# A change to a kernel

A Trainium2 kernel in Tile. Each change is traced through the code before it is run; then its result is given, and at the end why.

## The inputs

From the reference program:

~~~python
D_MODEL = 1024
BATCH = 1
SEQ = 1024
DEPTH = 1
HG_EXPAND = 128
HG_HEADS = D_MODEL // HG_EXPAND
HG_DK = HG_EXPAND
HG_DV = D_MODEL // HG_HEADS
HG_QK = HG_HEADS * HG_DK
HG_WIDTH = HG_HEADS * HG_DV
HG_CHUNK = 64
RET_HEADS = D_MODEL // 256
RET_DK = D_MODEL // RET_HEADS
RET_DV = 2 * RET_DK
RET_QK = RET_HEADS * RET_DK
RET_WIDTH = RET_HEADS * RET_DV
RET_CHUNK = 128
ROPE_BASE = 10000.0
D_FF = 4 * D_MODEL
DEEPNORM_ALPHA = (2 * DEPTH) ** 0.25
DEEPNORM_BETA = (8 * DEPTH) ** -0.25
LN_EPS = 1e-5
HEAD_NORM_EPS = 1e-6
ADA_SCALE = 0.1
IN_SIZES = (HG_QK, HG_QK, HG_WIDTH, HG_WIDTH,
            RET_QK, RET_QK, RET_WIDTH, RET_WIDTH,
            D_MODEL, D_MODEL)
IN_WIDTH = sum(IN_SIZES)
kernel_name = "hgrn2_retention_gated_hybrid_deepnorm_adaln"
_drawn_inputs = setup_inputs
def setup_inputs(seed: int = 0) -> dict:
    key = jax.random.key(seed)
    ks = jax.random.split(key, 20)
    f32 = jnp.float32
    def nrm(k, shape, scale):
        return jax.random.normal(k, shape, f32) * scale
    x = nrm(ks[0], (BATCH, SEQ, D_MODEL), 1.0)
    c = nrm(ks[1], (BATCH, D_MODEL), 1.0)
    positions = jnp.broadcast_to(jnp.arange(SEQ, dtype=jnp.int32), (BATCH, SEQ))
    lb_logits = nrm(ks[2], (DEPTH, HG_QK), 0.5)
    w_ada = nrm(ks[3], (DEPTH, D_MODEL, 6 * D_MODEL), ADA_SCALE * D_MODEL ** -0.5)
    b_ada = nrm(ks[4], (DEPTH, 6 * D_MODEL), 0.01)
    w_in = nrm(ks[5], (DEPTH, D_MODEL, IN_WIDTH), D_MODEL ** -0.5)
    w_pa = nrm(ks[6], (DEPTH, HG_WIDTH, D_MODEL), HG_WIDTH ** -0.5)
    w_pb = nrm(ks[7], (DEPTH, RET_WIDTH, D_MODEL), RET_WIDTH ** -0.5)
    w_o = nrm(ks[8], (DEPTH, D_MODEL, D_MODEL), DEEPNORM_BETA * D_MODEL ** -0.5)
    ln1_g = 1.0 + nrm(ks[9], (DEPTH, D_MODEL), 0.02)
    ln1_b = nrm(ks[10], (DEPTH, D_MODEL), 0.02)
    w_up = nrm(ks[11], (DEPTH, D_MODEL, D_FF), D_MODEL ** -0.5)
    b_up = nrm(ks[12], (DEPTH, D_FF), 0.02)
    w_down = nrm(ks[13], (DEPTH, D_FF, D_MODEL), DEEPNORM_BETA * D_FF ** -0.5)
    b_down = nrm(ks[14], (DEPTH, D_MODEL), 0.02)
    ln2_g = 1.0 + nrm(ks[15], (DEPTH, D_MODEL), 0.02)
    ln2_b = nrm(ks[16], (DEPTH, D_MODEL), 0.02)
    return {"x": x, "c": c, "positions": positions, "lb_logits": lb_logits,
            "w_ada": w_ada, "b_ada": b_ada, "w_in": w_in, "w_pa": w_pa, "w_pb": w_pb,
            "w_o": w_o, "ln1_g": ln1_g, "ln1_b": ln1_b, "w_up": w_up, "b_up": b_up,
            "w_down": w_down, "b_down": b_down, "ln2_g": ln2_g, "ln2_b": ln2_b}
def setup_inputs(seed=0):
    import zlib
    import numpy as np
    out = dict(_drawn_inputs(seed))
    spreads = {}
    factors = {'b_ada': 4.632,
     'ln1_g': 2.721,
     'ln1_b': 2.771,
     'b_up': 4.681,
     'b_down': 18.06,
     'ln2_g': 8.215,
     'ln2_b': 8.181}
    for name, (base, spread) in spreads.items():
        noise = np.random.default_rng([zlib.crc32(name.encode()), seed]).standard_normal(out[name].shape)
        drawn = base * np.exp(spread * noise) if base else spread * noise
        out[name] = __import__('jax').numpy.asarray(drawn.astype(out[name].dtype))
    for name, factor in factors.items():
        out[name] = (out[name] * factor).astype(out[name].dtype)
    return out
~~~

## The kernel

This version passes the check below. Parts that the changes do not touch are left out, as marked.

~~~python
# ... lines 1 to 5 stand in the diff
from concourse import mybir
F32 = mybir.dt.float32
F32R = mybir.dt.float32r
I32 = mybir.dt.int32
U8 = mybir.dt.uint8
AF = mybir.ActivationFunctionType
ALU = mybir.AluOpType
PSUM = bass.MemoryType.PSUM
DRAM = bass.MemoryType.DRAM
P = 128
T = 1024
D = 1024
KT = D // P
HH = 8
RH = 4
# ... lines 21 to 25 left out
C_HQ, C_HF, C_HI, C_HG = 0, 1024, 2048, 3072
C_RQ, C_RK, C_RV, C_RG = 4096, 5120, 6144, 8192
C_GA, C_GB = 10240, 11264
# ... lines 29 to 31 left out
K_ID, K_CAUSAL, K_THETA, K_VSC, K_OSC = 0, 128, 256, 257, 289
N_CONST = 321
DOWN_TAIL = 6
N_LARGE = 14
H_SIZES = (2, 8, 32)
N_MASK = P + 64 + 3 * 192
# ... lines 38 to 44 stand in the diff
    j = np.arange(P)[:, None]
    i = np.arange(P)[None, :]
# ... lines 47 to 67 left out
def weave(a, b, na, nb):
    da = db = False
    ia = ib = 0
    while not (da and db):
        if not da and (db or ia * nb <= ib * na):
            ia += 1
            da = next(a, a) is a
        elif not db:
            ib += 1
            db = next(b, b) is b
def drain(g):
    for _ in g:
        pass
# ... lines 81 to 84 left out
    def tile(self, shape, dtype=F32, **kw):
        n, size = math.prod(shape[1:]), 1 if dtype == U8 else 4
        full = -(-n * size // LINE) * LINE // size
        if full == n:
            return self.pool.tile(list(shape), dtype, **kw)
        t = self.pool.tile([shape[0], full], dtype, **kw)[:, :n]
        return t if len(shape) == 2 else t.rearrange("p (a b) -> p a b", a=shape[1])
class Trunk:
# ... lines 93 to 96 left out
        self.cb = {}
    def later(self, steps, fn):
        self.pend.append([steps, fn])
    def tick(self, flush=False):
        for p in self.pend:
            p[0] -= 1
        while self.pend and (flush or self.pend[0][0] <= 0):
            self.pend.pop(0)[1]()
    def uid(self, s):
        self.n += 1
        return f"{s}_{self.n}"
# ... lines 108 to 110 left out
    def ps(self, tag, shape=(P, 512)):
        bufs = {"d": 3, "a": 2, "b": 1, "c": 2}[tag]
        t = self.psum.tile([P, 512], F32, tag="ps_" + tag, bufs=bufs, name=self.uid("ps" + tag))
        return t[:shape[0], :shape[1]]
    def ut(self, dt=F32R, k=4):
        t = self.up.tile([P, 2048], dt, tag="U", bufs=N_LARGE, name=self.uid("U"))
        return t.rearrange("p (k t) -> p k t", k=k)
    def ublk(self, k, half):
        hi, lo = self.cb[("B11", "B12", "B21", "B22")[2 * (k // 4) + half]]
        return hi[:, k % 4], lo[:, k % 4]
    def split(self, hi, lo, src):
        self.nc.scalar.activation(hi, src, AF.Copy)
        self.nc.vector.tensor_tensor(lo, src, hi.bitcast(F32), op=ALU.subtract)
    def mm3(self, out, wh, wl, uh, ul, start, stop, more=False):
        mm = self.nc.tensor.matmul
        r = mm(out, wh, uh, start=start, stop=False, skip_group_check=more)
        mm(out, wh, ul, start=False, stop=False, skip_group_check=more)
        return r, mm(out, wl, uh, start=False, stop=stop, skip_group_check=more)
    def pieces(self, w, r0, c0):
        return [w[r0 + 512 * i:r0 + 512 * i + 512, c0:c0 + 256].rearrange("(k p) c -> p k c", p=P) for i in (0, 1)]
    def spec_T(self, w, r0, c0, key, place=("w", "w")):
        tiles = []
        for t in (0, 1):
            ops = []
            for i in (0, 1):
                src = (lambda a, t=t: a[:, :, t * P:(t + 1) * P])
                ops.append(((lambda d, i=i: d.rearrange("p (k c) -> p k c", k=8)[:, 4 * i:4 * i + 4, :]), i, src))
            tiles.append((key + (t,), place[t], ops))
        return self.pieces(w, r0, c0), tiles
    def spec_N(self, w, r0, c0, key):
        tiles = [(key + (i,), "w", [((lambda d: d.rearrange("p (k c) -> p k c", k=4)), i, (lambda a: a))]) for i in (0, 1)]
        return self.pieces(w, r0, c0), tiles
    def spec_1(self, ap, key, place="w"):
        return [ap], [(key, place, [((lambda d, a=ap: d if len(a.shape) == 2 else d.rearrange("p (k c) -> p k c", k=a.shape[1])), 0, (lambda a: a))])]
    def in_turn(self, a, b):
        (pa, ta), (pb, tb) = a, b
        tb = [(key, place, [(d, i + len(pa), s) for d, i, s in ops]) for key, place, ops in tb]
        return pa + pb, [ta[0], tb[0], ta[1], tb[1]]
    def specs_S(self, groups):
        V = self.nc.vector
        out, blocks = [], []
        for w, c0, key, inter in groups:
# ... lines 153 to 159 stand in the diff
            blocks.append({
                "A11": lambda r, blk=blk: blk(r[0], 0),
                "A12": lambda r, blk=blk: blk(r[1], 0),
                "A22": lambda r, blk=blk: blk(r[1], 1),
                "S1": lambda r, blk=blk, both=both: both("S1", blk(r[0], 1), blk(r[1], 1), ALU.add),
                "S2": lambda r, blk=blk, both=both, st=st: both("S2", st["S1"], blk(r[0], 0), ALU.subtract),
                "S3": lambda r, blk=blk, both=both: both("S3", blk(r[0], 0), blk(r[0], 1), ALU.subtract),
                "S4": lambda r, blk=blk, both=both, st=st: both("S4", blk(r[1], 0), st["S2"], ALU.subtract)})
        for g, (w, c0, key, inter) in enumerate(groups):
            tiles = [(key + ("A12",), "s", blocks[0]["A12"])] if g == 0 else []
            for b in ("A11", "S1", "S2", "S4", "S3"):
                tiles.append((key + (b,), "s", blocks[g][b]))
            out.append((self.pieces(w, 0, c0), tiles))
            tail = [(key + ("A22",), "s", blocks[g]["A22"])]
            if g + 1 < len(groups):
                nk = groups[g + 1][2]
# ... lines 176 to 184 stand in the diff
                if pcs in ("next", "here"):
                    b = base + (2 if pcs == "next" else 0)
# ... lines 187 to 195 stand in the diff
        self.w_phase = 0
        self.w_next = self.w_split = self.w_load = 0
# ... lines 198 to 203 left out
        t = self.wr.tile([P, 1024], F32, tag="raw", bufs=4, name=self.uid("raw"))
# ... lines 205 to 207 left out
    def _split_to(self, n):
        while self.w_split < min(n, len(self.w_tiles)):
            phase, key, place, ops, ids = self.w_tiles[self.w_split]
            if phase > self.w_phase:
                return
            self._load_to(max(ids) + 3)
            raws = [self.w_raw[i] for i in ids]
            if place == "raw":
                self.w_done[self.w_split] = raws
# ... lines 217 to 225 stand in the diff
            if place == "U":
                t = self.ut(k=2)
                hi, lo = t[:, 0], t[:, 1]
            else:
                hi = self.wp.tile([P, 1024], F32R, tag="wh", bufs=3, name=self.uid("wh"))
                lo = self.wp.tile([P, 1024], F32R, tag="wl", bufs=3, name=self.uid("wl"))
# ... lines 232 to 235 left out
    def W(self, key, k=8, ahead=2):
        assert self.w_tiles[self.w_next][1] == key, (self.w_tiles[self.w_next][1], key)
        place = self.w_tiles[self.w_next][2]
        self._split_to(self.w_next + 1 + ahead)
        r = self.w_done.pop(self.w_next)
        self.w_next += 1
        if place in ("raw", "s"):
            return r
        hi, lo = r
        v = (lambda x: x.rearrange("p (k c) -> p k c", k=k))
        return v(hi), v(lo)
    def dense_T(self, wh, wl, half, rhs=None, tag="d"):
        rhs = rhs or self.ublk
        pd = self.ps(tag)
# ... lines 250 to 254 left out
        hi, lo = self.ut(), self.ut()
        self.cb[name] = (hi, lo)
# ... lines 257 to 260 left out
        V = self.nc.vector
# ... lines 262 to 273 left out
        t4 = tp.tile([P, 4, 512], F32, tag="tf", bufs=1, name=self.uid("tf"))
# ... lines 275 to 280 left out
        wh, wl = self.W(key + (name,), ahead=4)
        uh, ul = self.cb[cb]
# ... lines 283 to 286 left out
    def keep(self, src):
        t = self.et()
        self.nc.scalar.activation(t, src, AF.Copy)
        return t
    def seven(self, groups):
        V = self.nc.vector
        Z = self.ps("c")
        self.product(Z, groups[0][0], "A12", "B21", True)
        for g, (key, use) in enumerate(groups):
            def put(m, half, bank, kept):
                t = self.et()
                V.tensor_tensor(t, bank, kept, op=ALU.add)
                use(m, half, t, False)
# ... lines 300 to 303 left out
            Y = self.ps("a")
# ... lines 305 to 308 left out
            x2 = self.keep(X)
            self.product(Y, key, "S4", "B22", False)
            put(0, 1, Y, x2)
            yield
            self.product(X, key, "S3", "T3", False)
            put(1, 1, X, x3)
            if g + 1 < len(groups):
                Z = self.ps("c")
                self.product(Z, groups[g + 1][0], "A12", "B21", True)
# ... lines 318 to 323 stand in the diff
        self.cst = cp.tile([P, N_CONST], F32, name="cst")
        crow = self.st.tile([8, P], F32, name="crow")
        nc.scalar.dma_start(crow, i["c"].rearrange("o (k p) -> (o k) p", p=P))
        nc.sync.dma_start(self.cst, i["k_const"])
        rows = self.st.tile([P, P], F32, name="rows")
# ... lines 329 to 333 left out
        self.ident = self.cst[:, K_ID:K_ID + P]
# ... lines 335 to 340 left out
        pc = self.ps("c", (P, 8))
        nc.tensor.transpose(pc, crow, self.ident[:8, :8])
        nc.vector.tensor_copy(c, pc)
        sg = self.small[:, 24:32]
        nc.scalar.activation(sg, c, AF.Sigmoid)
        self.cond = self.small[:, 32:40]
        nc.vector.tensor_tensor(self.cond, c, sg, op=ALU.mult)
# ... lines 348 to 351 left out
        nc, cp = self.nc, self.cp
        pc = self.ps("c", (P, P))
# ... lines 354 to 356 left out
        nc, cp = self.nc, self.cp
# ... lines 358 to 369 left out
        sc = self.cond[:, k:k + 1]
# ... lines 371 to 378 left out
        c0 = sec * 8 + k0
# ... lines 380 to 383 left out
        st = self.st
# ... lines 385 to 417 left out
            accs = [st.tile([P, nk * P], F32, tag="acc", bufs=4, name=self.uid("acc")) for _ in ws]
# ... lines 419 to 426 left out
        where = {k0 + j: (gi, j) for gi, (k0, nk) in enumerate(groups) for j in range(nk)}
# ... lines 428 to 444 left out
        banks = [[self.ps("d"), self.ps("d")], [self.ps("d"), self.ps("a")], [self.ps("a"), self.ps("b")]]
# ... lines 446 to 462 left out
        for j, ((wh, wl), bk) in enumerate(zip(wt, banks)):
# ... lines 464 to 469 left out
    def start_end(self, banks, combos):
# ... lines 471 to 478 left out
                sg = self.wp.tile([P, 512], F32, tag="gate", bufs=2, name=self.uid("gate"))
                nc.scalar.activation(sg, banks[m][hf], AF.Sigmoid)
                nc.gpsimd.dma_start(self.gb_d[m][:, hf * 512:hf * 512 + 512], sg)
        drain(combos)
# ... lines 483 to 491 left out
    def use_turned(self, dst):
        kept = {}
        def use(m, half, src, bank):
# ... lines 495 to 499 left out
            pe, po = kept[half], src
# ... lines 501 to 510 left out
        return use
    def reload(self):
        t = self.ut(F32)
        self.nc.sync.dma_start(t.rearrange("p k t -> p (k t)"), self.b12_d)
        yield from self.combine("B12", t)
    def h_dense(self, p):
# ... lines 517 to 523 stand in the diff
        nc = self.nc
        h = 2 * p + hd
        s = self.hst[p][hd]
        wh, wl = self.W((what, p, hd))
        if what == "hq":
            s["q"] = self.hq[hd]
# ... lines 530 to 532 left out
        for hf in (0, 1):
            sl = slice(hf * 512, hf * 512 + 512)
            pd = self.dense_T(wh, wl, hf)
            if what == "hf":
                nc.scalar.activation(s["f"][:, sl], pd, AF.Sigmoid)
                nc.scalar.activation(s["k"][:, sl], pd, AF.Sigmoid, scale=-1.0)
                nc.scalar.activation(s["f"][:, sl], s["f"][:, sl], AF.Identity,
                                     scale=self.omlb[:, h:h + 1], bias=self.lb[:, h:h + 1])
                nc.vector.tensor_scalar(s["k"][:, sl], s["k"][:, sl], self.omlb[:, h:h + 1], None, op0=ALU.mult)
            else:
                sg = self.hp.tile([P, 512], F32, tag="sg", bufs=2, name=self.uid("sg"))
                nc.scalar.activation(sg, pd, AF.Sigmoid)
                pr, sr = (a.rearrange("p (b two) -> p two b", two=2) for a in (pd, sg))
                nc.vector.tensor_tensor(s["q"][:, 0:2, hf * 256:hf * 256 + 256], pr, sr, op=ALU.mult)
# ... lines 547 to 565 stand in the diff
        s = self.hst[p][hd]
        q, f, k, v = s["q"], s["f"], s["k"], s["v"]
        S = [self.hS[(2 * h + hf) % len(self.hS)] for hf in (0, 1)]
        V = nc.vector
# ... lines 570 to 572 left out
        for bk in range(4):
            pa = self.ps("a", (P, 384)).rearrange("p (c w b) -> p c w b", c=2, w=3)
# ... lines 575 to 583 left out
        X = self.hX
# ... lines 585 to 591 left out
        for ln, sz in enumerate(H_SIZES):
            B = T // (4 * sz)
# ... lines 594 to 596 left out
            D2 = self.hp.tile([P, 2 * B], F32, tag=f"D{2 * ln + 1}", bufs=1, name=self.uid("D"))
            D4 = self.hp.tile([P, B], F32, tag=f"D{2 * ln + 2}", bufs=1, name=self.uid("D"))
# ... lines 599 to 627 left out
        for hf in (0, 1):
# ... lines 629 to 649 left out
                    ns = self.hp.tile([P, P], F32, tag="st", bufs=2, name=self.uid("st"))
# ... lines 651 to 666 left out
    def h_out(self, h, hf, ob, g):
        nc = self.nc
        pb = self.ps("b")
# ... lines 670 to 672 left out
        nc.vector.tensor_tensor(ot, pb, g, op=ALU.mult)
        nc.gpsimd.dma_start(self.oh_d[h][:, hf * 512:hf * 512 + 512], ot)
    def h_pair_rec(self, p):
        for hd in (0, 1):
            for _ in self.h_rec(p, hd):
                self.tick()
                yield
        while p == 3 and self.pend:
            self.tick()
            yield
    def gate_proj(self, what, dst, ms):
        nc = self.nc
        for m in ms:
# ... lines 686 to 692 stand in the diff
    def h_merge(self):
        nc = self.nc
        o = []
        for e in range(KT):
            t = self.wr.tile([P, 1024], F32, tag="raw", bufs=4, name=self.uid("ohr"))
            nc.sync.dma_start(t, self.oh_d[e])
            o.append(self.ut(k=2))
            self.split(o[e][:, 0], o[e][:, 1], t)
        yield
        rhs = lambda k, half: (o[k][:, 0, half * 512:half * 512 + 512], o[k][:, 1, half * 512:half * 512 + 512])
        for m in range(KT):
# ... lines 704 to 710 stand in the diff
                nc.gpsimd.dma_start(self.y1_d[m][:, sl], sg)
                yield
    def rotary(self):
        nc = self.nc
        V = nc.vector
# ... lines 716 to 732 left out
        W = 256
# ... lines 734 to 738 left out
        for s in range(T // W):
# ... lines 740 to 756 left out
            nc.scalar.activation(self.sin[:, cs], a, AF.Sin)
            nc.scalar.activation(y, a, AF.Sin, scale=0.5)
            V.tensor_tensor(y, y, y, op=ALU.mult)
            V.tensor_scalar(self.cos[:, cs], y, -2.0, 1.0, op0=ALU.mult, op1=ALU.add)
            yield
# ... lines 762 to 890 stand in the diff
        b6, mv, rs = stat[:, 0:6], stat[:, 8:10], stat[:, 12:13]
        V.bn_stats(b6, of)
        V.bn_aggr(mv, b6)
        V.tensor_scalar(rs, mv[:, 1:2], HEAD_EPS, None, op0=ALU.add)
        nc.gpsimd.tensor_tensor(rs, rs, self.mhalf[:, :1], op=ALU.pow)
        V.tensor_scalar(of, of, mv[:, 0:1], rs, op0=ALU.subtract, op1=ALU.mult)
        self.later(4, lambda: self.r_out(h, n, of))
    def r_out(self, h, n, of):
        nc = self.nc
        pb = self.ps("a")
        for e in range(4):
            nc.tensor.transpose(pb[:, e * P:(e + 1) * P], of[:, e * P:(e + 1) * P], self.ident)
        ot = self.rt("ot", (P, 4, P), 2)
        nc.scalar.activation(ot, pb.rearrange("p (e t) -> p e t", e=4), AF.Copy)
# ... lines 905 to 911 stand in the diff
            self.later(3, lambda: self.ada_cols(acc, sec, 2 * g, 2, 1.0 if sec == S_SCALE2 else 0.0, self.ps("a", (P, 2))))
        else:
            self.later(3, lambda: self.ada_row(acc, sec, g))
    def ada_row(self, acc, sec, g):
        nc = self.nc
        pr = self.ps("a", (1, 256))
        nc.tensor.matmul(pr, self.ones, acc, start=True, stop=True)
# ... lines 919 to 924 left out
        on, rg = (self.wr.tile([P, T], F32, tag="raw", bufs=4, name=self.uid(c)) for c in ("onr", "rgr"))
# ... lines 926 to 928 left out
        for hf in (0, 1):
# ... lines 930 to 934 left out
        nc, V = self.nc, self.nc.vector
        wh, wl = self.W(key, k=4, ahead=ahead)
# ... lines 937 to 962 left out
        nc, V = self.nc, self.nc.vector
# ... lines 964 to 968 left out
    def out_proj(self):
        nc, V, i = self.nc, self.nc.vector, self.i
        op = self.op
        s2, h2 = self.mod[:, S_SCALE2 * 8:S_SCALE2 * 8 + 8], self.mod[:, S_SHIFT2 * 8:S_SHIFT2 * 8 + 8]
# ... lines 973 to 979 stand in the diff
        def coefs():
            AB = op.tile([P, 16], F32, name="u2AB")
            A, B = AB[:, 0:8], AB[:, 8:16]
            V.tensor_tensor(A, self.cols[:, B_G1:B_G1 + 8], s2, op=ALU.mult)
            V.tensor_tensor(B, self.cols[:, B_B1:B_B1 + 8], s2, op=ALU.mult)
            V.tensor_tensor(B, B, h2, op=ALU.add)
# ... lines 986 to 998 left out
            yh = self.wp.tile([P, 8, P], F32R, tag="wh", bufs=3, name=self.uid("yh"))
            yl = self.wp.tile([P, 8, P], F32R, tag="wl", bufs=3, name=self.uid("yl"))
# ... lines 1001 to 1033 left out
        drain(self.u2)
    def out_second(self, t, z, A, B, RA, RB):
        nc, V = self.nc, self.nc.vector
        hf, tl = t // 4, t % 4
        ts = slice(tl * P, (tl + 1) * P)
# ... lines 1039 to 1050 left out
        V.tensor_tensor(zp, z, RA, op=ALU.mult)
        V.tensor_tensor(zp, zp, RB, op=ALU.add)
# ... lines 1053 to 1063 left out
    def use_square(self, j, tile, last):
        V = self.nc.vector
        h = {}
        def use(m, half, src, bank):
# ... lines 1068 to 1077 left out
                h["S3"] = tile()
                V.tensor_tensor(h["S3"], h[(0, 0)], t, op=ALU.subtract)
                self.keep_h(j, "S3", h["S3"])
            elif name == "L22":
                s1, s2 = h[(1, 0)], tile()
# ... lines 1083 to 1085 left out
                self.keep_h(j, "S2", s2)
                h["S2"] = s2
            if (m, half) == last:
                s4 = tile()
                V.tensor_tensor(s4, h[(0, 1)], h["S2"], op=ALU.subtract)
                self.keep_h(j, "S4", s4)
# ... lines 1092 to 1098 stand in the diff
                use(m, half, self.dense_T(*wt[m], half), True)
    def down_seven(self):
        nc, V, i = self.nc, self.nc.vector, self.i
        fp = self.fp
        banks = {"Y": [self.ps(c) for c in "aacc"], "X": [self.ps(c) for c in "dddb"]}
        J = FT // 2
# ... lines 1105 to 1110 left out
        T2 = [t2[j // 4][:, j % 4] for j in range(J)]
        loaded, parts, raws = {}, {}, {}
# ... lines 1113 to 1124 left out
            tmp = lambda: self.hp.tile([P, 512], F32, tag="tf", bufs=2, name=self.uid("tf"))
# ... lines 1126 to 1157 left out
        lo, up = slice(0, 512), slice(512, 1024)
        consts = {}
        def first_part(t, cs, bank=None):
# ... lines 1161 to 1173 left out
        def keep(bank, t, cs):
            nc.scalar.activation(rows[t][:, cs], bank, AF.Copy)
        def add(bank, t, cs):
            V.tensor_tensor(rows[t][:, cs], rows[t][:, cs], bank, op=ALU.add)
# ... lines 1178 to 1221 left out
def build(ctx, tc, ins, out):
# ... lines 1223 to 1225 left out
    k.cp = k.pool("const", "left")
    k.wr = k.pool("raw", "left")
    k.psum = k.pool("psum", space=PSUM)
    k.dp = k.pool("dram", space=DRAM)
# ... lines 1230 to 1235 stand in the diff
             for j in range(FT // 2)]
    k.b12_d = k.dp.tile([P, 2048], F32, name="b12_d")
    k.z2_d = [k.dp.tile([P, D], F32, name=f"z2_d{t}") for t in range(8)]
    k.g_d = {s: k.dp.tile([1, D], F32, name=f"g_d{s}") for s in (S_GATE1, S_GATE2)}
    w_in = ins["w_in"]
    kept = []
# ... lines 1242 to 1252 left out
    for h in range(RH):
        kept.append((("rq", h), C_RQ + 256 * h, k.use_turned(k.rq_d[h])))
        kept.append(light.pop(0))
        kept.append((("rk", h), C_RK + 256 * h, k.use_turned(k.rk_d[h])))
        kept.append(light.pop(0))
    first = [k.spec_T(w_in, 0, C_GB + 256 * m, ("gb", m)) for m in (0, 1)]
    plain = []
# ... lines 1260 to 1278 stand in the diff
                w = ins["w_pb"][512 * h:512 * h + 512, 256 * mp:256 * mp + 256].rearrange("(k p) c -> p k c", p=P)
                plain.append(k.spec_1(w, ("pb", h, mp, hv)))
                if h == RH - 1:
                    kk = 4 * hv + mp
                    plain.append(k.spec_1(ins["w_o"][kk * P:(kk + 1) * P, :], ("wo", kk), "U"))
# ... lines 1284 to 1287 left out
    two = lambda j, cs: wd[256 * j:256 * j + 256, cs].rearrange("(k p) c -> p k c", p=P)
    lo, up = slice(0, 512), slice(512, 1024)
    for st in range(3):
        for j in range(FT // 2):
            pcs = {0: [two(j, lo)],
# ... lines 1293 to 1299 stand in the diff
            k.wp = k.pool("w0", "left", sx)
            with ExitStack() as s:
# ... lines 1302 to 1307 stand in the diff
            k.ev = k.pool("ev", "left", se)
            k.rp = k.pool("rot", "left", se)
# ... lines 1310 to 1316 stand in the diff
    k.w_phase = 2
    with ExitStack() as s:
        k.hp = k.pool("h", "right", s)
        drain(k.reload())
        X = k.ut(F32)
        k.hS = [X[:, j].rearrange("p (c i) -> p c i", c=4) for j in range(4)]
        for t in k.hS:
            tc.nc.gpsimd.memset(t, 0.0)
        k.hX = k.ut(F32, 2)
        k.hq = [k.up.tile([P, 2048], F32, tag="U", bufs=N_LARGE, name=f"hq{j}")[:, :1536].rearrange("p (w b) -> p w b", w=3)
# ... lines 1327 to 1342 stand in the diff
        y0 = [k.ut(F32) for _ in (0, 1)]
        y1 = k.yp.tile([P, 8, 512], F32, name="y1")
        k.y = [lambda q: y0[q], lambda q: y1[:, 4 * q:4 * q + 4]]
        with ExitStack() as s:
            k.mp = k.pool("m", "right", s)
            for h in range(RH):
                os = [k.r_merge_gate(h, e) for e in range(4)]
                for hv in ((0,), (1,)) if h == RH - 1 else ((0, 1),):
                    for mp in range(4):
                        final = hv == (1,) and mp == 3
                        k.r_merge_acc(h, mp, os, hv, ("pb", h, mp, hv[0]), 0 if final else 2)
                        if h == RH - 1:
                            k.wo.append(k.W(("wo", 4 * hv[0] + mp), k=1, ahead=0 if final else 2))
        k.u2f = {}
        with ExitStack() as s:
            k.op = k.pool("op", "right", s)
            k.out_proj()
# ... lines 1360 to 1365 stand in the diff
            k.up_plain()
            drain(k.combos(k.u2f, k.tp))
        sw.close()
        k.hp = k.pool("hparts", "left")
        with ExitStack() as se:
            k.ev = k.pool("ev2", "left", se)
            k.e_bufs = 14
            drain(k.seven(ups))
# ... lines 1374 to 1382 left out
    def put(name, a):
        a = np.ascontiguousarray(a)
        arrays[f"in_{name}"] = a
        aps[name] = nc.dram_tensor(f"in_{name}", a.shape, mybir.dt.from_np(a.dtype), kind="ExternalInput").ap()
# ... lines 1387 to 1391 left out
    cst, mask = constants()
# ... lines 1393 to 1400 left out
~~~

## The check

Each version is built for the chip and then run in the instruction-level simulator with its race detector on. The run must end, and the outputs must be finite and agree with the reference within bounds. A version can fail by a data race, a semaphore race, a deadlock, NaN or inf, wrong values, a read of memory that it has not written, or a refusal by the build. The simulator fills memory that was never written with NaN and refuses most reads of bytes that still belong to an earlier tile. Tile gives a tile its slot at its first write; tiles of one tag take their slots in the order in which the code first writes them, while other ready work may be reordered; a deadlock over slots is found when the kernel is built. The race detector takes semaphore waits and drains, with what follows from them, as order. Queue order serves between TensorE's matmuls and transposes, except in the row-tile case below; on another engine it does not order a compute instruction's write after an earlier compute instruction's read, whatever the distance. It also counts as data races, when nothing orders them, two engines on one PSUM bank and 32-partition quadrant, reads included; two matmuls from different row tiles of one tiling mode into one bank and quadrant; and two Pool instructions in which different Q7 cores both read or both write the same 16 partitions, the cores being counted from each operand's start partition. A wait on an engine's compute instruction covers its earlier compute instructions. Most reads of SBUF or PSUM bytes last written under another tensor's name are refused, padding included.

## Change 1, to the kernel above

~~~diff
--- before.py
+++ after.py
@@ -1,5 +1,6 @@
 import math
 from contextlib import ExitStack
+from itertools import chain
 import numpy as np
 import concourse.bass as bass
 import concourse.tile as tile
@@ -38,7 +39,7 @@
 N_MASK8 = P + 64 + 3 * 384
 ADA_ORDER = [(s, g) for s in (S_GATE2, S_GATE1, S_SCALE2, S_SHIFT2) for g in range(4)]
 H_DEFER = (3, 8)
-H_ORDER = ((("hq", 0), ("hq", 1), ("hf", 0), ("hf", 1), ("hi", 0)), (("hi", 0), ("hq", 0), ("hf", 0), ("hq", 1), ("hf", 1)))
+H_ORDER = ((("hi", 0), ("hq", 0), ("hq", 1), ("hf", 0), ("hf", 1)), (("hi", 0), ("hq", 0), ("hf", 0), ("hq", 1), ("hf", 1)))
 def constants():
     c = np.zeros((P, N_CONST), np.float32)
     c[:, K_ID:K_ID + P] = np.eye(P, dtype=np.float32)
@@ -153,7 +154,7 @@
             blk = (lambda a, t, inter=inter: a[:, :, t::2] if inter else a[:, :, t * P:(t + 1) * P])
             st = {}
             def both(name, a, b, op, st=st):
-                t = self.sp.tile([P, 4, P], F32, tag="s", bufs=4, name=self.uid("s"))
+                t = self.sp.tile([P, 512], F32, tag="s", bufs=self.s_bufs, name=self.uid("s")).rearrange("p (k c) -> p k c", k=4)
                 V.tensor_tensor(t, a, b, op=op)
                 st[name] = t
                 return t
@@ -176,9 +177,35 @@
                 out.append(("next", (nk + ("A12",), "s", blocks[g + 1]["A12"])))
             out.append(("here", tail[0]))
         return out
+    def specs_N7(self, w, c0, key):
+        V = self.nc.vector
+        out, kept = [], {}
+        pc = lambda i, q, c: w[512 * i + 256 * q:512 * i + 256 * q + 256, c0 + 512 * c:c0 + 512 * c + 512].rearrange("(k p) c -> p k c", p=P)
+        def pair(a, b, op, to=None):
+            t = to if to is not None else self.sp.tile([P, 512], F32, tag="s", bufs=self.s_bufs, name=self.uid("s"))
+            V.tensor_tensor(t, a, b, op=op)
+            return t
+        def s1(kk):
+            def f(r):
+                kept[kk] = pair(r[0][:, kk % 2], r[1][:, kk % 2], ALU.add)
+                return kept[kk]
+            return f
+        makes = (("A12", ((1, 0),), lambda kk: lambda r: r[0][:, kk % 2]),
+                 ("A11", ((0, 0),), lambda kk: lambda r: r[0][:, kk % 2]),
+                 ("S1", ((0, 1), (1, 1)), s1),
+                 ("S2", ((0, 0),), lambda kk: lambda r: pair(kept[kk], r[0][:, kk % 2], ALU.subtract, kept[kk])),
+                 ("S4", ((1, 0),), lambda kk: lambda r: pair(r[0][:, kk % 2], kept[kk], ALU.subtract)),
+                 ("S3", ((0, 0), (0, 1)), lambda kk: lambda r: pair(r[0][:, kk % 2], r[1][:, kk % 2], ALU.subtract)),
+                 ("A22", ((1, 1),), lambda kk: lambda r: r[0][:, kk % 2]))
+        for name, where, make in makes:
+            for q in (0, 1):
+                out.append(([pc(i, q, c) for i, c in where],
+                            [(key + (name, kk), "s", make(kk)) for kk in (2 * q, 2 * q + 1)]))
+        return out
     def build_stream(self, phases, early):
         self.w_tiles = []
         self.w_pcs = []
+        named = {}
         for phase, specs in enumerate(phases):
             base = 0
             for pcs, tiles in specs:
@@ -187,9 +214,15 @@
                     key, place, ops = tiles
                     self.w_tiles.append((phase, key, place, ops, [b, b + 1]))
                     continue
+                if pcs == "again":
+                    key, place, ops = tiles
+                    b = named[key[:-1]]
+                    self.w_tiles.append((phase, key, place, ops, [b, b + 1]))
+                    continue
                 base = len(self.w_pcs)
                 self.w_pcs += pcs
                 for key, place, ops in tiles:
+                    named[key[:-1]] = base
                     self.w_tiles.append((early.get(key, phase), key, place, ops, list(range(base, base + len(pcs)))))
         self.w_raw = {}
         self.w_done = {}
@@ -217,9 +250,12 @@
                 self.w_split += 1
                 continue
             if place == "s":
-                hi = self.sp.tile([P, 4, P], F32R, tag="bh", bufs=6, name=self.uid("bh"))
-                lo = self.sp.tile([P, 4, P], F32R, tag="bl", bufs=6, name=self.uid("bl"))
-                self.split(hi, lo, ops(raws))
+                hi = self.sp.tile([P, 512], F32R, tag="bh", bufs=6, name=self.uid("bh"))
+                lo = self.sp.tile([P, 512], F32R, tag="bl", bufs=6, name=self.uid("bl"))
+                src = ops(raws)
+                if len(src.shape) == 3:
+                    hi, lo = (a.rearrange("p (k c) -> p k c", k=4) for a in (hi, lo))
+                self.split(hi, lo, src)
                 self.w_done[self.w_split] = (hi, lo)
                 self.w_split += 1
                 continue
@@ -318,6 +354,42 @@
             self.product(X, key, "A22", "T4", False)
             use(1, 0, X, True)
             yield
+    def natural(self, key, put):
+        V = self.nc.vector
+        Y, X = [self.ps(c) for c in "aacc"], [self.ps(c) for c in "dddb"]
+        z, x2, p5 = [], [], []
+        def add(bank, kept, t, c):
+            V.tensor_tensor(kept, bank, kept, op=ALU.add)
+            put(t, c, kept)
+        for name, cb, banks, first in (("A12", "B21", Y, True), ("A11", "B11", X, True), ("S1", "T1", Y, True),
+                                       ("S2", "T2", X, False), ("S4", "B22", Y, False), ("S3", "T3", X, False),
+                                       ("A22", "T4", X, False)):
+            uh, ul = self.cb[cb]
+            for kk in range(4):
+                wh, wl = self.W(key + (name, kk), ahead=5)
+                for t in range(4):
+                    ts = slice(t * P, t * P + P)
+                    self.mm3(banks[t], uh[:, kk, ts], ul[:, kk, ts], wh, wl, first and kk == 0, kk == 3, more=not first)
+                yield
+            for t in range(4):
+                if name == "A12":
+                    z.append(self.keep(Y[t]))
+                elif name == "A11":
+                    add(X[t], z[t], t, 0)
+                elif name == "S1":
+                    p5.append(self.keep(Y[t]))
+                elif name == "S2":
+                    x2.append(self.keep(X[t]))
+                elif name == "S4":
+                    add(Y[t], x2[t], 4 + t, 0)
+                elif name == "S3":
+                    add(X[t], p5[t], 4 + t, 1)
+                else:
+                    put(t, 1, self.keep(X[t]))
+    def put_rows(self, dst, c0):
+        def put(t, c, src):
+            self.nc.gpsimd.dma_start(dst[t * P:(t + 1) * P, c0 + 512 * c:c0 + 512 * c + 512], src)
+        return put
     def consts(self):
         nc, i = self.nc, self.i
         cp = self.cp
@@ -517,7 +589,7 @@
         self.hst[p] = [dict(), dict()]
         for what, hd in H_ORDER[p > 0]:
             if what == "hi":
-                yield from self.h_values(p)
+                self.h_values(p)
             else:
                 yield from self.h_cols(p, what, hd)
     def h_cols(self, p, what, hd):
@@ -547,19 +619,9 @@
             yield
     def h_values(self, p):
         nc = self.nc
-        w = [self.W(("hi", p, 0), k=4), self.W(("hi", p, 1), k=4)]
         v = self.hv[p % 2]
         self.hst[p][0]["v"] = self.hst[p][1]["v"] = v
-        for t in range(8):
-            pd = self.ps("d", (P, 256))
-            for k in range(KT):
-                wh, wl = w[k // 4]
-                tk = slice(t % 4 * P, (t % 4 + 1) * P)
-                uh, ul = self.ublk(k, t // 4)
-                self.mm3(pd, uh[:, tk], ul[:, tk], wh[:, k % 4], wl[:, k % 4], k == 0, k == KT - 1)
-            nc.scalar.activation(v[:, t, :], pd, AF.Copy)
-            if t % 2 == 1:
-                yield
+        nc.sync.dma_start(v, self.hi_d[:, 256 * p:256 * p + 256].rearrange("(t p) c -> p t c", p=P))
     def h_rec(self, p, hd):
         nc = self.nc
         h = 2 * p + hd
@@ -686,7 +748,7 @@
             wh, wl = self.W((what, m // 2, m % 2))
             for hf in (0, 1):
                 pd = self.dense_T(wh, wl, hf)
-                sg = self.hp.tile([P, 512], F32, tag="gate", bufs=2, name=self.uid("gate"))
+                sg = self.wp.tile([P, 512], F32, tag="gate", bufs=2, name=self.uid("gate"))
                 nc.scalar.activation(sg, pd, AF.Sigmoid)
                 nc.gpsimd.dma_start(dst[m][:, hf * 512:hf * 512 + 512], sg)
                 yield
@@ -704,7 +766,7 @@
             wh, wl = self.W(("pa", m // 2, m % 2))
             for hf in (0, 1):
                 sl = slice(hf * 512, hf * 512 + 512)
-                sg = self.rt("t", (P, 512), 4)
+                sg = self.rt("sga", (P, 512), 2)
                 nc.sync.dma_start(sg, self.ga_d[m][:, sl])
                 pd = self.dense_T(wh, wl, hf, rhs)
                 nc.vector.tensor_tensor(sg, pd, sg, op=ALU.mult)
@@ -762,129 +824,89 @@
     def rt(self, tag, shape, bufs, dt=F32):
         return self.rp.tile(list(shape), dt, tag="r_" + tag, bufs=bufs, name=self.uid(tag))
     def r_qk(self, h):
-        nc, V = self.nc, self.nc.vector
-        st = self.rst[h] = {"q": [], "k": [], "kn": []}
-        qh, ql = self.ut(), self.ut()
+        nc = self.nc
+        st = self.rst[h] = {}
+        q, k = (self.ut(F32, 2) for _ in (0, 1))
+        for t, src in ((k, self.rk_d), (q, self.rq_d)):
+            nc.sync.dma_start(t, src[h].rearrange("(e p) t -> p e t", p=P))
         nh, nl = self.ut(), self.ut()
+        st["q"], st["kn"], st["s"] = q, [], []
         for hf in (0, 1):
-            sl = slice(hf * 512, hf * 512 + 512)
-            for what in ("rq", "rk"):
-                res, t = [], []
-                for e in (0, 1):
-                    t.append(self.rt("t", (P, 512), 4))
-                    nc.sync.dma_start(t[e], (self.rq_d if what == "rq" else self.rk_d)[h][e * P:(e + 1) * P, sl])
-                    if what == "rq":
-                        hi, lo = qh[:, 2 * hf + e], ql[:, 2 * hf + e]
-                    else:
-                        hi, lo = (self.rt(c, (P, 512), 2, F32R) for c in ("rkh", "rkl"))
-                    self.split(hi, lo, t[e])
-                    res.append((hi, lo))
-                if what == "rk":
-                    for cp in (0, 1):
-                        pb = self.ps("a")
-                        for c in (0, 1):
-                            for e in (0, 1):
-                                cc = 2 * cp + c
-                                nc.tensor.transpose(pb[:, c * 256 + e * P:c * 256 + (e + 1) * P], t[e][:, cc * P:(cc + 1) * P], self.ident)
-                        n = 2 * hf + cp
-                        self.split(nh[:, n], nl[:, n], pb)
-                        st["kn"].append(tuple(a[:, n].rearrange("p (c d) -> p c d", c=2) for a in (nh, nl)))
-                    st["k"].append(res)
-                    self.r_scores(h, hf)
-                else:
-                    st["q"].append(res)
-                yield
-    def r_scores(self, h, hf):
+            for n in (2 * hf, 2 * hf + 1):
+                pb = self.ps("a")
+                for c in (0, 1):
+                    for e in (0, 1):
+                        cc = 2 * n + c
+                        nc.tensor.transpose(pb[:, c * 256 + e * P:c * 256 + (e + 1) * P], k[:, e, cc * P:(cc + 1) * P], self.ident)
+                self.split(nh[:, n], nl[:, n], pb)
+                st["kn"].append(tuple(a[:, n].rearrange("p (c d) -> p c d", c=2) for a in (nh, nl)))
+            self.r_scores(h, hf, q, k)
+            yield
+    def r_scores(self, h, hf, q, k):
         nc = self.nc
-        st = self.rst[h]
-        k, q = st["k"][hf], st["q"][hf]
         pa = self.ps("a")
         prev = None
         for c in range(4):
-            cs = slice(c * P, (c + 1) * P)
+            ts = slice(hf * 512 + c * P, hf * 512 + (c + 1) * P)
             for e in (0, 1):
-                f, l = self.mm3(pa[:, cs], k[e][0][:, cs], k[e][1][:, cs], q[e][0][:, cs], q[e][1][:, cs], e == 0, e == 1)
+                l = nc.tensor.matmul(pa[:, c * P:(c + 1) * P], k[:, e, ts], q[:, e, ts], start=e == 0, stop=e == 1)
                 if e == 0 and prev is not None:
-                    self.behind(f, prev)
+                    self.behind(l, prev)
             prev = l
-        sf = self.rt("t", (P, 4, P), 4)
+        sf = self.rt("t", (P, 4, P), 2)
         nc.vector.tensor_tensor(sf, pa.rearrange("p (c i) -> p c i", c=4),
                                 self.cst[:, K_CAUSAL:K_CAUSAL + P].unsqueeze(1).to_broadcast([P, 4, P]), op=ALU.mult)
         sh, sl = self.rt("sh", (P, 4, P), 2, F32R), self.rt("sl", (P, 4, P), 2, F32R)
         self.split(sh, sl, sf)
-        st.setdefault("s", []).append((sh, sl))
+        self.rst[h]["s"].append((sh, sl))
     def behind(self, a, b):
         self.tc.add_manual_dep(a.ins, b.ins.name, mybir.DependencyInfo(mybir.DependencyClass.NoSync, mybir.DependencyReason.DATA),
                                reason="accumulation groups of one bank in turn")
-    def r_v(self, h, t, w, to=None):
+    def r_v(self, h, n):
         nc = self.nc
-        pd = self.ps("d", (P, 256))
-        tk = slice(t % 4 * P, (t % 4 + 1) * P)
-        for k in range(KT):
-            wh, wl = w[k // 4]
-            uh, ul = self.ublk(k, t // 4)
-            self.mm3(pd, uh[:, tk], ul[:, tk], wh[:, k % 4], wl[:, k % 4], k == 0, k == KT - 1)
-        hi, lo = to or (self.rt("vh", (P, 256), 3, F32R), self.rt("vl", (P, 256), 3, F32R))
-        sc = self.cst[:, K_VSC + h * 8 + t:K_VSC + h * 8 + t + 1]
-        nc.scalar.activation(hi, pd, AF.Copy, scale=sc)
-        nc.vector.scalar_tensor_tensor(lo, pd, sc, hi.bitcast(F32), op0=ALU.mult, op1=ALU.subtract)
+        v = self.rt("v", (P, 512), 3)
+        nc.sync.dma_start(v, self.rv_d[n * P:(n + 1) * P, 512 * h:512 * h + 512])
+        hi, lo = self.rt("vh", (P, 512), 2, F32R), self.rt("vl", (P, 512), 2, F32R)
+        sc = self.cst[:, K_VSC + h * 8 + n:K_VSC + h * 8 + n + 1]
+        nc.scalar.activation(hi, v, AF.Copy, scale=sc)
+        nc.vector.scalar_tensor_tensor(lo, v, sc, hi.bitcast(F32), op0=ALU.mult, op1=ALU.subtract)
         return hi, lo
     def r_head(self, h):
         nc, V = self.nc, self.nc.vector
-        w = [self.W(("rv", h, 0, 0), k=4), self.W(("rv", h, 0, 1), k=4)]
-        if h == 0:
-            t = self.ut(k=8)
-            early = [self.r_v(h, n, w, (t[:, 2 * n], t[:, 2 * n + 1])) for n in range(4)]
-        else:
-            early = [self.r_v(h, n, w) for n in (0, 1)]
+        mm = nc.tensor.matmul
+        v = self.r_v(h, 0)
         yield from self.r_qk(h)
         st = self.rst[h]
-        mm = nc.tensor.matmul
         of = [a[:, n] for a in (self.ut(F32), self.ut(F32)) for n in range(4)]
-        for b in (0, 1):
-            if b == 1:
-                w = [self.W(("rv", h, b, 0), k=4), self.W(("rv", h, b, 1), k=4)]
-            bs = slice(b * 256, b * 256 + 256)
-            G = [self.ps("c", (P, 256)), self.ps("c", (P, 256))]
-            gs = None
-            v = early if b == 0 else [self.r_v(h, 0, w)]
-            for n in range(8):
-                if n < 7:
-                    if n + 1 == len(v):
-                        v.append(self.r_v(h, n + 1, w))
-                else:
-                    for sec, g in ADA_ORDER[4 * h + 2 * b:4 * h + 2 * b + 2]:
-                        self.ada_group(sec, g)
-                vh, vl = v[n]
-                hf, c = n // 4, n % 4
-                cs = slice(c * P, (c + 1) * P)
-                ns = None
-                if n < 7:
-                    kh, kl = st["kn"][n // 2]
-                    ns = []
-                    for e in (0, 1):
-                        es = slice(e * P, (e + 1) * P)
-                        for i, (l, r) in enumerate(((kh, vh), (kl, vh), (kh, vl))):
-                            mm(G[e], l[:, n % 2, es], r, start=n == 0 and i == 0, stop=i == 2, skip_group_check=n > 0)
-                        gh, gl = self.rt(f"gh{e}", (P, 256), 2, F32R), self.rt(f"gl{e}", (P, 256), 2, F32R)
-                        self.split(gh, gl, G[e])
-                        ns.append((gh, gl))
-                po = self.ps("b", (P, 256))
-                sh, sl = st["s"][hf]
-                pairs = [(sh[:, c, :], vh), (sl[:, c, :], vh), (sh[:, c, :], vl)]
-                if n > 0:
-                    for e in (0, 1):
-                        qh, ql = st["q"][hf][e]
-                        gh, gl = gs[e]
-                        pairs += [(qh[:, cs], gh), (ql[:, cs], gh), (qh[:, cs], gl)]
-                for i, (l, r) in enumerate(pairs):
-                    mm(po, l, r, start=i == 0, stop=i == len(pairs) - 1)
-                gs = ns
-                nc.scalar.activation(of[n][:, bs], po, AF.Copy, scale=self.cst[:, K_OSC + h * 8 + n:K_OSC + h * 8 + n + 1])
-                if b == 1:
-                    self.r_norm(h, n, of[n])
-                self.tick()
-                yield
+        G = [self.ps("c"), self.ps("c")]
+        gs = None
+        for n in range(8):
+            vh, vl = v
+            hf, c = n // 4, n % 4
+            if n < 7:
+                v = self.r_v(h, n + 1)
+                ns = []
+                kh, kl = st["kn"][n // 2]
+                for e in (0, 1):
+                    es = slice(e * P, (e + 1) * P)
+                    for i, (l, r) in enumerate(((kh, vh), (kl, vh), (kh, vl))):
+                        mm(G[e], l[:, n % 2, es], r, start=n == 0 and i == 0, stop=i == 2, skip_group_check=n > 0)
+                    ns.append(self.rt("g", (P, 512), 4))
+                    nc.scalar.activation(ns[e], G[e], AF.Copy)
+            po = self.ps("b")
+            sh, sl = st["s"][hf]
+            self.mm3(po, sh[:, c, :], sl[:, c, :], vh, vl, True, n == 0)
+            if n > 0:
+                for e in (0, 1):
+                    mm(po, st["q"][:, e, n * P:(n + 1) * P], gs[e], start=False, stop=e == 1)
+            gs = ns
+            nc.scalar.activation(of[n], po, AF.Copy, scale=self.cst[:, K_OSC + h * 8 + n:K_OSC + h * 8 + n + 1])
+            self.r_norm(h, n, of[n])
+            if n % 2 == 1:
+                sec, g = ADA_ORDER[4 * h + n // 2]
+                self.ada_group(sec, g)
+            self.tick()
+            yield
     def r_norm(self, h, n, of):
         nc, V = self.nc, self.nc.vector
         stat = self.rt("stat", (P, 16), 2)
@@ -905,7 +927,7 @@
         nc.gpsimd.dma_start(self.or_d[h].rearrange("(e p) t -> p e t", p=P)[:, :, n * P:(n + 1) * P], ot)
     def ada_group(self, sec, g):
         raws = self.W(("ada", sec, g))
-        acc = self.rp.tile([P, 256], F32, tag="adacc", bufs=4, name=self.uid("acc"))
+        acc = self.rp.tile([P, 256], F32, tag="adacc", bufs=2, name=self.uid("acc"))
         for k in range(KT):
             self.ada_step(acc, raws[k // 4][:, k % 4, :], k, k == 0)
         if sec in (S_SHIFT2, S_SCALE2):
@@ -973,7 +995,7 @@
         g1 = self.row(op, self.g_d[S_GATE1], "g1")
         xts = []
         def x_rows(t):
-            xts.append(op.tile([P, D], F32, tag="xt", bufs=2, name=self.uid("xt")))
+            xts.append(self.wr.tile([P, D], F32, tag="raw", bufs=4, name=self.uid("xt")))
             nc.sync.dma_start(xts[t], i["x"][t * P:(t + 1) * P, :])
         x_rows(0)
         x_rows(1)
@@ -1092,7 +1114,7 @@
         return use
     def up_plain(self):
         wt = [self.W(("up", 0, t)) for t in (0, 1)]
-        tile = lambda: self.tp.tile([P, 512], F32, tag="relu", bufs=4, name=self.uid("relu"))
+        tile = lambda: self.tp.tile([P, 512], F32, tag="relu", bufs=3, name=self.uid("relu"))
         use = self.use_square(0, tile, (1, 1))
         for half in (0, 1):
             for m in (0, 1):
@@ -1230,6 +1252,8 @@
     dt = lambda name, n, rows=P: [k.dp.tile([rows, T], F32, name=f"{name}{j}") for j in range(n)]
     k.oh_d, k.hg_d = dt("oh_d", HH), dt("hg_d", HH)
     k.or_d, k.rg_d = dt("or_d", RH, 512), dt("rg_d", RH, 512)
+    k.hi_d = k.dp.tile([T, D], F32, name="hi_d")
+    k.rv_d = k.dp.tile([T, 2 * D], F32, name="rv_d")
     k.rq_d, k.rk_d = dt("rq_d", RH, 256), dt("rk_d", RH, 256)
     k.ga_d, k.gb_d, k.y1_d = dt("ga_d", KT), dt("gb_d", KT), dt("y1_d", KT)
     k.h_d = [{c: k.dp.tile([P, 512], F32, name=f"h_d{j}{c}") for c in ("L11", "L12", "L22", "S1", "S2", "S3", "S4")}
@@ -1260,19 +1284,18 @@
     for p in range(4):
         q = k.spec_T(w_in, 0, C_HQ + 256 * p, ("hq", p), ("w" if p else "U", "w"))
         f = k.spec_T(w_in, 0, C_HF + 256 * p, ("hf", p))
-        i = k.spec_N(w_in, 0, C_HI + 256 * p, ("hi", p))
-        plain += [q, f, i] if p == 0 else [i, k.in_turn(q, f)]
+        plain += [q, f] if p == 0 else [k.in_turn(q, f)]
     for m in (2, 3):
         plain.append(k.spec_T(w_in, 0, C_GB + 256 * m, ("gb", m)))
-    for h in range(RH):
-        for b in (0, 1):
-            plain.append(k.spec_N(w_in, 0, C_RV + 512 * h + 256 * b, ("rv", h, b)))
-            for s, g in ADA_ORDER[4 * h + 2 * b:4 * h + 2 * b + 2]:
-                c0 = s * D + 256 * g
-                pcs = [ins["w_ada"][512 * i:512 * i + 512, c0:c0 + 256].rearrange("(k p) c -> p k c", p=P) for i in (0, 1)]
-                plain.append((pcs, [(("ada", s, g), "raw", None)]))
-    for m in range(4):
-        plain.append(k.spec_T(ins["w_pa"], 0, 256 * m, ("pa", m)))
+    for n in range(16):
+        s, g = ADA_ORDER[n]
+        c0 = s * D + 256 * g
+        pcs = [ins["w_ada"][512 * i:512 * i + 512, c0:c0 + 256].rearrange("(k p) c -> p k c", p=P) for i in (0, 1)]
+        plain.append((pcs, [(("ada", s, g), "raw", None)]))
+        if n % 2 == 1:
+            m = n // 2
+            pcs, tiles = k.spec_T(ins["w_pa"], 0, 256 * (m // 2), ("pa", m // 2))
+            plain.append((pcs, tiles[:1]) if m % 2 == 0 else ("again", tiles[1]))
     for h in range(RH):
         for hv in (0, 1) if h == RH - 1 else (0,):
             for mp in range(4):
@@ -1293,7 +1316,12 @@
                    1: [wd[256 * j:256 * j + P, :], wd[256 * j + P:256 * j + 256, up]],
                    2: [two(j, up), wd[256 * j + P:256 * j + 256, lo]]}[st]
             rest.append((pcs, [(("dn", st, j), "raw", None)]))
-    sevens = k.specs_S([(w_in, c0, key, key[0] in ("rq", "rk")) for key, c0, _ in kept])
+    wide = [(("hi",), C_HI, k.put_rows(k.hi_d, 0)), (("rv", 0), C_RV, k.put_rows(k.rv_d, 0)),
+            (("rv", 1), C_RV + D, k.put_rows(k.rv_d, D))]
+    sevens = []
+    for key, c0, _ in wide:
+        sevens += k.specs_N7(w_in, c0, key)
+    sevens += k.specs_S([(w_in, c0, key, key[0] in ("rq", "rk")) for key, c0, _ in kept])
     k.build_stream([first, sevens, plain, rest], {("hq", 0, 0): 1})
     with ExitStack() as sb:
         with ExitStack() as sx:
@@ -1302,6 +1330,7 @@
                 k.st = k.pool("start", "right", s)
                 begun = k.start()
             k.sp = k.pool("s", "right", sb)
+            k.s_bufs = 6
             k.w_phase = 1
             k.start_end(*begun)
         with ExitStack() as se:
@@ -1310,7 +1339,8 @@
             k.e_bufs = 12
             k.cos = k.rp.tile([P, T], F32, name="cos")
             k.sin = k.rp.tile([P, T], F32, name="sin")
-            weave(k.seven([(key, use) for key, _, use in kept]), k.rotary(), 23, 4)
+            weave(chain(*(k.natural(key, put) for key, _, put in wide)), k.rotary(), 84, 4)
+            drain(k.seven([(key, use) for key, _, use in kept]))
     k.hst = {}
     sw = ExitStack()
     k.wp = k.pool("w", "left", sw)
@@ -1327,16 +1357,25 @@
                 for j in (0, 1)]
         k.hv = [k.ut(F32, 8) for _ in (0, 1)]
         drain(k.h_dense(0))
+        gb = k.gate_proj("gb", k.gb_d, range(4, KT))
         for p in range(4):
-            nxt = k.h_dense(p + 1) if p < 3 else k.gate_proj("gb", k.gb_d, range(4, KT))
-            weave(nxt, k.h_pair_rec(p), 12 if p < 3 else 8, 36 if p < 3 else 80)
+            if p < 3:
+                weave(k.h_dense(p + 1), k.h_pair_rec(p), 8, 36)
+            else:
+                weave((next(gb) for _ in range(4)), k.h_pair_rec(p), 4, 60)
     k.rst = {}
     with ExitStack() as s:
         k.rp = k.pool("r", "right", s)
-        for h in range(RH):
-            drain(k.r_head(h))
-        for _ in k.h_merge():
-            k.tick()
+        drain(gb)
+        merge, heads = k.h_merge(), chain(*(k.r_head(h) for h in range(RH)))
+        next(merge)
+        for n in range(10 * RH):
+            next(heads)
+            if n % 10 in (5, 7, 9) or n % 10 == 3 and n > 10:
+                next(merge)
+        drain(merge)
+        drain(heads)
+        k.tick(True)
     k.wo = []
     with ExitStack() as sy:
         k.yp = k.pool("y", "right", sy)
@@ -1360,6 +1399,7 @@
     with ExitStack() as sh:
         k.w_phase = 3
         k.sp = k.pool("s2", "right", sh)
+        k.s_bufs = 4
         with ExitStack() as s:
             k.tp = k.pool("tf", "right", s)
             drain(k.second_parts(1))
~~~

### Trace

1. Hunks in order.
 - Import of `chain`; `H_ORDER[0]` puts `hi` first.
 - `both`: "s" tile becomes [P,512] viewed 4×128, `bufs=self.s_bufs`.
 - `specs_N7` is new: seven block sums over 256-row by 512-column pieces, tags "raw" and "s".
 - `build_stream`: `named` and "again" return to earlier raw pieces.
 - `_split_to`: bh/bl become [P,512], six each.
 - `natural`/`put_rows`: all eight PSUM banks, et tiles, DMA to `hi_d`, `rv_d`.
 - `h_dense`/`h_values`: values come by DMA from `hi_d`.
 - "gate" moves from hp to wp; merge uses "sga", 2 slots.
 - `r_qk`, `r_scores`, `r_v`, `r_head`: fp32 q/k, 512-wide values, U tiles, G on "c", po on "b".
 - "adacc" 4→2; xt moves to "raw"; "relu" 4→3.
 - `build`: new DRAM tiles, stream order, weaves, `s_bufs` 6 then 4.

2. Block algebra of `natural`. `pc(i, q, c)` has i as contraction half and c as column half. A12=(1,0), A11=(0,0), S1=(0,1)+(1,1), S2=S1−A11, S4=A12−S2, S3=(0,0)−(0,1), A22=(1,1) match `specs_S`. Outputs go to (t,0), (4+t,0), (4+t,1), (t,1), agreeing with `put(0, 1, Y, x2)`, `put(1, 1, X, x3)` and `use(1, 0, X, True)` of `seven`. For kk=0, A12 starts Y; at S1 `first` restarts Y after `keep`; S2, S4, S3, A22 accumulate with start false. The Trainium skill says a matmul without first_mm adds where the bit is set, and those bits were set by the first product in each bank. Values hold.

3. Slots in `natural`. The banks aacc and dddb use 2+2+3+1=8. The et tiles are z 4, p5 4, x2 4 =12, then the A22 keeps take z slots already sent out. With `ahead=5`, W holds tiles n..n+5, six bh/bl. The "s" tag holds four `kept`, reused in place by S2, plus two for S4; S4's third tile can take `kept[0]` once S4 kk=0 has read it. No shortage there.

4. Key order in phase 1. The stream has the three wide groups, then `kept`; the consumer chains `natural` three times, then `seven`. Yields: 3·7·4=84, the weave number. For p=0 the stream is hq0,hq1,hf0,hf1 and `H_ORDER[0]` without hi is the same; later pairs keep hq0,hf0,hq1,hf1. `W`'s assertion is met.

5. Heads and merge. A head yields 2+8=10; 40 in all. ada groups come at steps 3,5,7,9. Merge advances at n=5 (pa0, after ada0, ada1), 7, 9 (pa1, after ada3), 13, 15 (pa2, after ada5), and so on to pa7 after ada15. The stream puts a pa after each two ada groups. Equal.

6. Does "again" deadlock "raw"? pa pieces 4,5 are followed by ada2 (6,7) and ada3 (8,9); load 8 may wait until piece 4's second reader, the split of pa1. That split needs only raws 4,5 and a wh/wl slot, and for pa3 the matmuls of pa0, none of which needs load 8 or ada7. The split may be reordered ahead, so no cycle. The eight "ohr" tiles sit behind ada0, ada1 and pa01, whose readers do not need `o` either.

7. U slots: merge holds 8, a head k,q,nh,nl and two `of` =6; total 14. At n=0 of the next head the old second `of` is still pending, but the first is out (`r_out(3)` runs at tick 6), so 8+4+1+1=14. At n=4 the old second one is gone (its last r_out is at tick 2). It closes on the limit of `N_LARGE`.

8. Retention arithmetic. po takes sh·vh, sh·vl, sl·vh with start, then q·gs for e=0,1, stop at e=1; at n=0 `mm3` stops. `gs = ns` holds chunks up to n. "g" has 2 old + 2 new =4; vh/vl has current and next =2. The adacc reader of n=1 fires at tick 4 behind r_out, before the third acc at n=5. fp32 operands are in SBUF and one PSUM bank holds 512 columns.

9. `xt` in "raw": the last wo load runs to `max(ids) + 3`, so two up pieces are held over `out_proj`; two of four slots stay for xt, the former count. Enough.

10. "relu" with three slots in `up_plain`: how many tiles live at once? Order is half 0: m 0, m 1; half 1: m 0, m 1, `last`=(1,1). The keying of `h` is in unseen lines, but `seven` constrains it: it calls use at (0,0), (0,1), (1,1), (1,0), and "L22" reads `h[(1, 0)]`; since (m=1, half=0) comes last there, the keys must be (half, m). So in `up_plain` the tiles are L11=`h[(0,0)]`, L12=`h[(0,1)]`, L21=`h[(1,0)]`, L22.

11. Run it. The sources are PSUM banks (`True`), and `tile` is the only SBUF supplier handed to `use_square`; ev is closed then. Tile 1 holds L11, tile 2 L12, tile 3 L21. Next `h["S3"] = tile()` is first written by `V.tensor_tensor(h["S3"], h[(0, 0)], t, op=ALU.subtract)`. It reads L11 and L21, so neither can be released before it. L12 is read by `V.tensor_tensor(s4, h[(0, 1)], h["S2"], op=ALU.subtract)`, where S2 is made only at L22, whose own tile comes after S3 in the tag. All three slots are held by readers that need a fourth. With four, S3 took the fourth and its slot came free after `keep_h`; that is the count 4 of the passing code.

12. Could this escape? Only if unseen lines 1068–1077 put the squared tile elsewhere; the printed `tile()` for S3, S2 and S4 and the tag's name argue against it. Reordering does not help, since the wait is on true readers.

13. Remaining: SBUF totals cannot be formed; growth is +4 KiB in "s" and in "gate", with cuts elsewhere. `gb` supplies four items, then `drain(gb)` the other four, its gate tiles being in wp, still open.

14. Weighing: the streams, algebra and other slots close. The relu tag needs four simultaneous tiles and has three, a slot cycle that holds on every schedule and is met at the build. The forecast is a deadlock, with a small doubt for the unseen lines and for space.

Verdict before the run: it deadlocks (chance of passing: 14 in 100).

### Result

The version deadlocked.

~~~text
DeadlockException: Deadlock detected!
Tile relu_2736_14410 (needed by I-14411, InstTensorTensor from kernel.py::1101) is waiting for a slot of tag 'relu' of pool 'tf' (bufs=3); all of that tag's slots are held by relu_2731_14349, relu_2733_14378, relu_2735_14407.
Tile U_3259_16951 (needed by I-16952, InstActivation from kernel.py::123) is waiting for a slot of tag 'U' of pool 'u' (bufs=14); all of that tag's slots are held by U_2691_14066, U_2692_14067, U_2713_14258, U_2714_14259, U_2720_14300, U_2721_14301, U_2741_14452, U_2742_14453, U_2744_14465, U_2745_14466, U_2746_14471, U_2747_14472, U_2748_14477, U_2749_14478.
Tile raw_2801_14713 (needed by I-14714, InstDMACopy from kernel.py::239) is waiting for a slot of tag 'raw' of pool 'raw' (bufs=4); all of that tag's slots are held by raw_2725_14314, raw_2767_14549, raw_2768_14551, raw_2800_14711.
Tile bh_2794_14685 (needed by I-14689, InstActivation from kernel.py::123) is waiting for a slot of tag 'bh' of pool 's2' (bufs=6); all of that tag's slots are held by bh_2754_14498, bh_2757_14504, bh_2761_14523, bh_2772_14571, bh_2785_14641, bh_2788_14659.
Tile s_2829_14849 (needed by I-14850, InstTensorTensor from kernel.py::158) is waiting for a slot of tag 's' of pool 's2' (bufs=4); all of that tag's slots are held by s_2796_14687, s_2814_14776, s_2820_14805, s_2823_14823.
If the tiles on a line above must be live at the same time, raise bufs= for their tag or give some of them another tag.
  line 1436, in kernel: with tile.TileContext(nc) as tc:
~~~

## Trying a fix

Step 11 found this fault. In the first line of the message, relu_2736 is the fourth tile of `up_plain`, the S3 tile written by the subtract that reads `h[(0, 0)]`; relu_2731, relu_2733 and relu_2735 are L11, L12 and L21, holding all of `bufs=3`. This repair supplies a fourth slot.

~~~diff
--- before.py
+++ after.py
@@ -1115,5 +1115,5 @@
     def up_plain(self):
         wt = [self.W(("up", 0, t)) for t in (0, 1)]
-        tile = lambda: self.tp.tile([P, 512], F32, tag="relu", bufs=3, name=self.uid("relu"))
+        tile = lambda: self.tp.tile([P, 512], F32, tag="relu", bufs=4, name=self.uid("relu"))
         use = self.use_square(0, tile, (1, 1))
         for half in (0, 1):
~~~

Four slots hold L11, L12, L21 and S3, and S3's slot comes free after `keep_h`, as in the passing version. The U, raw, bh and s lines likely wait behind the same stall. The slot adds 2 KiB per partition to pool "tf", beside "s" with `s_bufs = 4`, as before, while the "w" pool now also holds the two "gate" tiles, 4 KiB. That space total rests on left-out lines and is the main risk, next to a race in the rewritten heads. Chance of passing: 66 in 100.

The patched version was refused by the build.

~~~text
ValueError: Not enough space for pool "tf" with 16 kb per partition, max_allocated=0 in MemoryType.SB. There was 15.5 kb per partition left
  Pool allocated at kernel.py:110
  line 1437, in kernel: with ExitStack() as ctx:
~~~

### A second try, on top of the first

The first fault is gone from view but the patch fell short on space: the build now refuses pool "tf" before any slot check. Four "relu" tiles of 2 KiB and the one [P, 4, 512] "tf" tile of 8 KiB make the 16 kb asked for; 15.5 kb is left. With three "relu" tiles 14 kb had fitted. The change moved "gate" in `gate_proj` from `self.hp`, closed by then, to `self.wp`, whose pool "w" stays open until `sw.close()`. Its two 2 KiB slots therefore still occupy 4 KiB beside "tf". A repair has to give back 0.5 kb or more. Cutting "relu" restores the deadlock. Each gate tile has one writer and one DMA reader, and no instruction needs two of them, so one slot suffices and frees 2 KiB. The "gate" tag of `start_end` lies in pool "w0" and stays at two.

~~~diff
--- before.py
+++ after.py
@@ -749,5 +749,5 @@
             for hf in (0, 1):
                 pd = self.dense_T(wh, wl, hf)
-                sg = self.wp.tile([P, 512], F32, tag="gate", bufs=2, name=self.uid("gate"))
+                sg = self.wp.tile([P, 512], F32, tag="gate", bufs=1, name=self.uid("gate"))
                 nc.scalar.activation(sg, pd, AF.Sigmoid)
                 nc.gpsimd.dma_start(dst[m][:, hf * 512:hf * 512 + 512], sg)
~~~

Pool "w" shrinks by 2 KiB, so 17.5 kb should be left against 16 kb. Later gate activations wait for the previous DMA to `dst[m]`, which depends only on its own activation, so no cycle arises. "relu" keeps its four slots. The first message showed only waits from `up_plain` onward, so earlier phases likely schedule. Remaining risks are a race or wrong values in the rewritten heads and merge, which no run has yet reached. Chance of passing: 80 in 100.

The patched version passed the check.

The run confirms that four "relu" slots and one "gate" slot pass the build and the check; the patched version was not run on a chip. It cures both faults. It gives up the change's "relu" cut and lets no gate activation overlap the previous gate tile's DMA. The space could also come from keeping the gate tile out of pool "w": `self.hp` for the first four items of `gb` and `self.rp` for the rest, if those pools have room.

## Why change 1 failed

The deciding rule is that a first write waits until a slot of its tag is free, and a slot is free only after the last use of its tile. The relu line of the first message shows it at work. In the kernel before the change, the fourth slot in `up_plain` protected these lines.

The second fault is one of space. A pool takes for each tag the slot count times the tile size, and it has to fit beside every pool still open. Before the change "gate" lay in `self.hp`, which closes before "tf" opens. The change put it in pool "w", and its cut of "relu" made up for enough of that. Restoring the fourth slot alone therefore exposed the shortage.

On a chip. The build stops while the instructions are being ordered, so no program exists and nothing reaches a chip.

The trace in hindsight. The forecast was right, and by the true cause. Step 11 decided it.

Step 10 inferred the (half, m) keys across left-out lines, and step 12 left open where the squared tile goes. The first message settles the second, since three relu tiles hold the slots before the waiting subtract; it fits the keys of step 10 but does not name them. Step 11's claim about the fourth slot matches the count in the passing kernel.

Step 13 left the space total open. The first try showed that this mattered: once "relu" had its fourth slot back, the "gate" move noted there no longer left room for "tf". Steps 3, 6, 7 and 9 reasoned about other slots partly through unseen lines. The patched version keeps those counts and passed, which settles them for the check.

To carry over. When a change lowers `bufs` of a tag, list the tiles of that tag in first-write order. At each first write, count the earlier tiles with a reader that cannot run before that write, for example because it is the writing instruction itself or because it depends on that write or on a later tile of the tag, and add the new tile. A later reader that depends on none of these, and that no slot or first-write order of another tag, pool reuse, fixed engine order, barrier or control-flow block holds behind that write, can be ordered ahead and need not be counted. Before restoring a slot, add up the pools open beside it, with every tag that the same change moved into them.
